# A change to a kernel

A Trainium2 kernel in Tile for eight cores. Each change is traced through the code before it is run; then its result is given, and at the end why.

## The inputs

From the reference program:

~~~python
D_MODEL = 1024
BATCH = 1
SEQ = 256
DEPTH = 2
N_A_LAYERS = DEPTH // 2
N_B_LAYERS = DEPTH - N_A_LAYERS
RMS_EPS = 1e-6
GATED_NORM_EPS = 1e-5
SSM_EXPAND = 2
SSM_D_INNER = SSM_EXPAND * D_MODEL
SSM_HEAD_DIM = 64
SSM_N_HEADS = SSM_D_INNER // SSM_HEAD_DIM
SSM_N_GROUPS = 8
SSM_D_STATE = 128
SSM_CONV = 4
SSM_CHUNK = 128
SSM_CONV_DIM = SSM_D_INNER + 2 * SSM_N_GROUPS * SSM_D_STATE
SSM_IN_DIM = SSM_D_INNER + SSM_CONV_DIM + SSM_N_HEADS
ATT_PATTERNS = ((128, 1), (512, 4), (2048, 16))
ATT_N_GROUPS = len(ATT_PATTERNS)
ATT_HEAD_DIM = 128
ATT_HEADS_PER_GROUP = 8
ATT_KV_HEADS_PER_GROUP = 2
ATT_Q_DIM = ATT_N_GROUPS * ATT_HEADS_PER_GROUP * ATT_HEAD_DIM
ATT_KV_DIM = ATT_N_GROUPS * ATT_KV_HEADS_PER_GROUP * ATT_HEAD_DIM
ATT_OUT_DIM = ATT_HEADS_PER_GROUP * ATT_HEAD_DIM
ROPE_DIM = ATT_HEAD_DIM // 4
ROPE_THETA = 500000.0
FFN_DIM = 2816
FFN_CONV = 3
kernel_name = 'yoco_mamba2_dilated_attn_hybrid'
~~~

The reference program's inputs, by name, type and shape, before any split over the cores:

~~~text
x: bfloat16 [1, 256, 1024]
a_norm: bfloat16 [1, 1024]
ssm_w_in: bfloat16 [1, 1024, 6176]
ssm_conv_w: bfloat16 [1, 4, 4096]
ssm_conv_b: bfloat16 [1, 4096]
ssm_dt_bias: bfloat16 [1, 32]
ssm_a_log: bfloat16 [1, 32]
ssm_d: bfloat16 [1, 32]
ssm_norm: bfloat16 [1, 2048]
ssm_w_out: bfloat16 [1, 2048, 1024]
kv_norm: bfloat16 [1024]
w_kv: bfloat16 [1024, 1536]
b_norm: bfloat16 [1, 1024]
att_w_q: bfloat16 [1, 1024, 3072]
att_w_o: bfloat16 [1, 1024, 1024]
ffn_norm: bfloat16 [2, 1024]
ffn_w_up: bfloat16 [2, 1024, 5632]
ffn_conv_w: bfloat16 [2, 3, 5632]
ffn_w_down: bfloat16 [2, 2816, 1024]
final_norm: bfloat16 [1024]
~~~

## The kernel

This version passes the check below.

~~~python
import numpy as np
import ml_dtypes
import concourse.bass as bass
import concourse.tile as tile
from concourse import mybir
BF = mybir.dt.bfloat16
F32 = mybir.dt.float32
F16 = mybir.dt.float16
U16 = mybir.dt.uint16
AF = mybir.ActivationFunctionType
ALU = mybir.AluOpType
ENG = mybir.EngineType
GRP = [list(range(8))]
S8 = ("core_a", "core_b", "hbm")
LNEXP = "natural_log_exp_and_others"
D = 1024
T = 256
FF = 2816
FC = 352
NEG = -1.0e30
SCALE = 128.0 ** -0.5
NJ = (128, 128, 96)
def input_shard_spec():
    return {
        "ssm_norm": (None, S8),
        "ssm_dt_bias": (None, S8),
        "ssm_a_log": (None, S8),
        "ssm_d": (None, S8),
        "ssm_w_out": (None, None, S8),
        "att_w_o": (None, None, S8),
        "ffn_w_down": (None, None, S8),
        "final_norm": (S8,),
    }
def _consts():
    p = np.arange(128)[:, None]
    f = np.arange(128)[None, :]
    neg = lambda ok: np.where(ok, 0.0, NEG)
    causal = f <= p
    upper = f >= p
    m4 = (p - f) % 4 == 0
    m16 = (p - f) % 16 == 0
    early = np.concatenate([(p == f), (p <= f), (p > f), neg(upper)], axis=1).astype(ml_dtypes.bfloat16)
    rt = np.zeros((128, 128))
    for i in range(16):
        rt[i + 16, i] = -1.0
        rt[i, i + 16] = 1.0
    late = np.concatenate(
        [neg(causal), neg(causal & m4), neg(causal & m16), neg(upper), neg(upper & m4), neg(upper & m16),
         neg(upper), neg(m4), neg(m16), neg(causal), neg(m4), neg(m16), rt],
        1,
    ).astype(ml_dtypes.bfloat16)
    inv = np.power(np.float32(500000.0), -np.arange(0, 32, 2, dtype=np.float32) / 32)
    ang = np.arange(T, dtype=np.float32)[None, :] * inv[:, None]
    cos = np.ones((32, T), np.float32)
    sin = np.zeros((32, T), np.float32)
    cos[0:16] = np.cos(ang)
    cos[16:32] = np.cos(ang)
    sin[0:16] = np.sin(ang)
    sin[16:32] = np.sin(ang)
    trig = np.concatenate([cos, sin], 1)
    flat = np.concatenate([np.ones((32, T)), np.zeros((32, T))], 1)
    trigs = np.stack([trig] * 6 + [flat] * 2 + [trig * SCALE]).astype(np.float16)
    sel = np.zeros((8, 128, 256), np.float32)
    for c in range(8):
        sel[c, :, (c // 4) * 128 : (c // 4) * 128 + 128] = np.eye(128)
    return early, late, trigs, sel.astype(np.float16)
def kernel(tc, ins, outs):
    from contextlib import ExitStack
    nc = tc.nc
    with ExitStack() as es:
        P = es.enter_context(tc.sbuf_pool(name="main", bufs=1))
        PS = es.enter_context(tc.psum_pool(name="ps", bufs=1))
        es.enter_context(tc.manual_schedule(engines={ENG.PE, ENG.Activation, ENG.DVE, ENG.Pool, ENG.SP}))
        _body(tc, nc, P, PS, ins, outs[0])
def _body(tc, nc, P, PS, ins, out):
    V, A, G, PE, SP = nc.vector, nc.scalar, nc.gpsimd, nc.tensor, nc.sync
    def sb(name, shape, dt=BF, **kw):
        return P.tile(shape, dt, name=name, **kw)
    def bank(name, shape, dt=F32, tag="mm"):
        return PS.tile(shape, dt, name=name, tag=tag, bufs={"mm": 4, "cv": 2, "sm": 2}[tag])
    def mm(o, l, r, s, e):
        PE.matmul(o, l, r, start=s, stop=e, skip_group_check=True)
    early_np, late_np, trig_np, sel_np = _consts()
    early_d = nc.inline_tensor(early_np, name="c_early")
    late_d = nc.inline_tensor(late_np, name="c_late")
    trig_d = nc.inline_tensor(trig_np, name="c_trig")
    sel_d = nc.inline_tensor(sel_np, name="c_sel")
    x_in = ins["x"]
    w_in = ins["ssm_w_in"]
    yall = [sb(f"yall{h}", [128, 8, 2, 128], F16) for h in range(2)]
    xal = {n: [sb(f"xal{n}{h}", [128, 8, 128], F16) for h in range(2)] for n in "abc"}
    hal = {i: [[sb(f"ha{i}{h}{j}", [NJ[j], 8, 128], F16) for j in range(3)] for h in range(2)] for i in range(2)}
    kval = [sb(f"kval{h}", [128, 8, 192], F16) for h in range(2)]
    oal = [sb(f"oal{h}", [128, 8, 128], F16) for h in range(2)]
    pal = [sb(f"pal{h}", [128, 8, 130], U16) for h in range(2)]
    recv = yall + [t for n in "abc" for t in xal[n]] + [t for i in range(2) for h in range(2) for t in hal[i][h]]
    recv += kval + oal + pal
    xt = sb("xt", [128, 2, D], tag="big0")
    ce = sb("ce", [128, 4, 128])
    A.dma_start(out=ce[:], in_=early_d[:].rearrange("p (a b) -> p a b", b=128))
    def load_x(t):
        SP.dma_start(out=xt[:, t, :], in_=x_in[0, t * 128 : t * 128 + 128, :])
    load_x(0)
    rowa = sb("rowa", [8, 128])
    G.dma_start(out=rowa[:], in_=ins["a_norm"][0, :].rearrange("(a b) -> a b", b=128))
    A.preload_act_table_set(LNEXP)
    pid = SP.partition_id()
    pidg = G.partition_id()
    def wcols(name, col, n, k=8):
        t = sb(name, [128, k, n], tag=name)
        SP.dma_start(
            out=t[:], in_=w_in[0, :, bass.ds(col, n)].rearrange("(k p) c -> p k c", p=128)
        )
        return t
    rows4 = sb("rows4", [4, 512])
    rown = sb("rown", [2, 128])
    brow = sb("brow", [1, 4, 128])
    h12 = sb("h12", [128, 3, 4])
    cw = ins["ssm_conv_w"][0].rearrange("t (s c) -> t s c", s=4)
    cbias = ins["ssm_conv_b"]
    for i, n in enumerate(("ssm_dt_bias", "ssm_a_log")):
        G.dma_start(out=h12[:, i, :], in_=ins[n][0:1, :].broadcast_to([128, 4]))
    G.dma_start(out=rows4[:, 256:512].rearrange("t (s c) -> t s c", s=2), in_=cw[:, 2:4, bass.ds(pidg * 128, 128)])
    G.dma_start(
        out=brow[:, 2:4, :],
        in_=cbias[0:1, :].rearrange("o (s c) -> o s c", s=4)[:, 2:4, bass.ds(pidg * 128, 128)],
    )
    G.dma_start(out=rows4[:, 0:256], in_=ins["ssm_conv_w"][0, :, bass.ds(pidg * 256, 256)])
    G.dma_start(out=brow[:, 0:2, :], in_=cbias[0:1, bass.ds(pidg * 256, 256)].rearrange("o (j c) -> o j c", c=128))
    G.dma_start(out=rown[:], in_=ins["ssm_norm"][0, :].rearrange("(j c) -> j c", c=128))
    G.dma_start(out=h12[:, 2, :], in_=ins["ssm_d"][0:1, :].broadcast_to([128, 4]))
    wB = wcols("wB", pid * 128 + 4096, 128)
    wdt = wcols("wdt", pid * 4 + 6144, 4)
    load_x(1)
    wC = wcols("wC", pid * 128 + 5120, 128)
    wxs = wcols("wxs", pid * 256 + 2048, 256)
    wz = wcols("wz", pid * 256, 256)
    rowb = sb("rowb", [32, 128])
    rowc = sb("rowc", [12, FC])
    SP.dma_start(
        out=rowc[:],
        in_=ins["ffn_conv_w"].rearrange("l t (g f) -> (l t g) f", g=2)[:, bass.ds(pid * FC, FC)],
    )
    for i, n in enumerate(("kv_norm", "b_norm")):
        src = ins[n][:] if n == "kv_norm" else ins[n][0, :]
        SP.dma_start(out=rowb[8 * i : 8 * i + 8, :], in_=src.rearrange("(a b) -> a b", b=128))
    SP.dma_start(out=rowb[16:32, :], in_=ins["ffn_norm"][:, :].rearrange("l (a b) -> (l a) b", b=128))
    xo = sb("xo", [128, 2, 128])
    SP.dma_start(
        out=xo[:], in_=x_in[0, :, bass.ds(pid * 128, 128)].rearrange("(t p) c -> p t c", p=128)
    )
    w_out = sb("w_out", [128, 16, 128])
    SP.dma_start(out=w_out[:], in_=ins["ssm_w_out"][0].rearrange("(k p) c -> p k c", p=128))
    wup = [sb(f"wup{i}", [128, 8, 2, FC]) for i in range(2)]
    wd = [sb("wd0", [128, 8, 2, 128]), None]
    wd2 = [sb("wd20", [96, 8, 128]), None]
    def gate(dst, src):
        V.tensor_copy(dst, src)
    def load_up(i, g, src=None):
        if src is not None:
            gate(wup[i][0:1, 0, g, 0:1], src)
        SP.dma_start(
            out=wup[i][:, :, g, :],
            in_=ins["ffn_w_up"][i, :, bass.ds(pid * FC + g * FF, FC)].rearrange("(k p) c -> p k c", p=128),
        )
    def load_down(i, src=None):
        dsrc = ins["ffn_w_down"][i].rearrange("(r q) c -> r q c", q=FC)
        if src is not None:
            gate(wd[i][0:1, 0, 0, 0:1], src)
            gate(wd2[i][0:1, 0, 0:1], src)
        SP.dma_start(
            out=wd[i][:], in_=dsrc[:, 0:256].rearrange("r (q two) c -> q r two c", two=2)
        )
        SP.dma_start(out=wd2[i][:], in_=dsrc[:, 256:FC].rearrange("r q c -> q r c"))
    load_up(0, 0)
    load_up(0, 1)
    ident, tri, stri, uneg = ce[:, 0, :], ce[:, 1, :], ce[:, 2, :], ce[:, 3, :]
    onesD = sb("onesD", [128, 128])
    V.memset(onesD[:], 1.0 / D)
    ones = sb("ones", [128, T])
    V.memset(ones[:], 1.0)
    u = sb("u", [128, 4, 3 + T], F16)
    V.memset(u[:, :, 0:3], 0.0)
    uf = [sb(f"uf{j}", [NJ[j], 2, 2 + T], F16) for j in range(3)]
    for j in range(3):
        V.memset(uf[j][:, :, 0:2], 0.0)
    identh = sb("identh", [128, 128], F16)
    V.tensor_copy(identh[:], ident)
    identf = sb("identf", [128, 128], F32)
    cc = None
    def warm(n):
        w = bank(f"warm{warm.i}", [128, 512], tag="cv")
        warm.i += 1
        for _ in range(n):
            mm(
                w[:].rearrange("p (a b) -> p a b", a=2), onesD[:], ones[:, None, :].broadcast_to([128, 2, T]), True, True
            )
    warm.i = 0
    eps6 = sb("eps6", [128, 1], F32)
    eps5 = sb("eps5", [128, 1], F32)
    V.memset(eps6[:], 1e-6)
    V.memset(eps5[:], 1e-5)
    lns = [sb(f"lns{i}", [128, 129], F32) for i in range(2)]
    def rsq(dst, src, eps, scale=1.0):
        lns.reverse()
        l = lns[0][:, 0 : src.shape[1]]
        A.activation(l, src, AF.Ln, bias=eps[:], scale=scale)
        A.activation(dst, l, AF.Exp, scale=-0.5)
    ssq = sb("ssq", [128, 2], F32)
    r0 = sb("r0", [128, 2], F32)
    junks = sb("junks", [128, 2, D], tag="big2")
    xT = sb("xT", [128, 8, T], F16, tag="xT")
    dgf = sb("dgf", [128, 2, 128], F16)
    rr = sb("rr", [128, T], F32)
    vt = sb("vt", [128, 16], F32)
    dg = sb("dg", [128, 4, 4, 128], tag="wF")
    tps = {}
    pj = {}
    cvp = {}
    H = [slice(0, 128), slice(128, 256)]
    def xsq(t):
        A.activation(junks[:, t, :], xt[:, t, :], AF.Square, scale=1.0 / 32, accum_out=ssq[:, t : t + 1])
    def xtrans(t):
        tps[t] = [bank(f"xtp{t}{b}", [128, 4, 128], BF) for b in range(2)]
        for k in range(8):
            PE.transpose(tps[t][k // 4][:, k % 4, :], xt[:, t, k * 128 : k * 128 + 128], ident)
    def xevac(t, nv):
        for k in range(nv):
            V.tensor_scalar(xT[:, k, H[t]], tps[t][k // 4][:, k % 4, :], an[:, k : k + 1], None, ALU.mult)
        for k in range(nv, 8):
            A.activation(xT[:, k, H[t]], tps[t][k // 4][:, k % 4, :], AF.Copy, scale=an[:, k : k + 1])
    def xnorm(t):
        rsq(r0[:, t : t + 1], ssq[:, t : t + 1], eps6)
        A.activation(dgf[:, t, :], ident, AF.Copy, scale=r0[:, t : t + 1])
    def rrow(t):
        rr_ps = bank(f"rr_ps{t}", [128, 128], tag="sm")
        mm(rr_ps[:], ones[:, 0:128], dgf[:, t, :], True, True)
        A.activation(rr[:, H[t]], rr_ps[:], AF.Copy)
    def taps(i0):
        vt_ps = bank(f"vt_ps{i0}", [128, 8], BF, tag="cv")
        for i in range(2):
            PE.transpose(
                vt_ps[:, i * 4 : i * 4 + 4], rows4[:, (i0 + i) * 128 : (i0 + i) * 128 + 128], ident[0:4, 0:4]
            )
        V.tensor_copy(vt[:, i0 * 4 : i0 * 4 + 8], vt_ps[:])
    def mk_dg(eng, i):
        for t in range(4):
            eng.tensor_scalar(dg[:, i, t, :], ident, vt[:, 4 * i + t : 4 * i + t + 1], None, ALU.mult)
    def proj(p, c, parts=(0, 1)):
        if 0 in parts:
            pj[p, c] = bank(f"pj{p}{c}", [128, 2, 128])
        for i in parts:
            w = [wxs[:, :, 0:128], wxs[:, :, 128:256], wB[:], wC[:], wz[:, :, 0:128], wz[:, :, 128:256]][2 * p + i]
            for k in range(8):
                mm(pj[p, c][:, i, :], w[:, k, :], xT[:, k, H[c]], k == 0, k == 7)
    def evac_u(p, c):
        dst = u[:, 2 * p : 2 * p + 2, 3 + c * 128 : 131 + c * 128] if p < 2 else zr[:, :, H[c]]
        V.tensor_tensor(dst, pj[p, c][:], rr[:, None, H[c]].broadcast_to([128, 2, 128]), ALU.mult)
    def conv(p, c):
        cvp[p, c] = ps = bank(f"cv{p}{c}", [128, 2, 128], tag="cv")
        for i in range(2):
            for t in range(4):
                mm(ps[:, i, :], dg[:, 2 * p + i, t, :], u[:, 2 * p + i, c * 128 + t : c * 128 + t + 128], t == 0, False)
            mm(ps[:, i, :], brow[:, 2 * p + i, :], ones[0:1, 0:128], False, True)
    sgt = {}
    def sig(*pcs):
        src = {}
        for pc in pcs:
            src[pc] = cvp[pc][:] if pc[0] < 2 else zr[:, :, H[pc[1]]]
            sgt[pc] = sb(f"sgm{pc[0]}{pc[1]}", [128, 2, 128], F32, tag="th", bufs=2)
        for pc in pcs:
            A.activation(sgt[pc][:], src[pc], AF.Relu, bias=c40[:])
        for pc in pcs:
            A.activation(sgt[pc][:], sgt[pc][:], AF.Exp, scale=-1.0, bias=c40[:])
        for pc in pcs:
            A.activation(sgt[pc][:], sgt[pc][:], AF.Ln, bias=1.0)
        for pc in pcs:
            A.activation(sgt[pc][:], sgt[pc][:], AF.Exp, scale=-1.0)
    def silu_out(p, c):
        src = cvp[p, c][:] if p < 2 else zr[:, :, H[c]]
        dst = act[:, 2 * p : 2 * p + 2, H[c]] if p < 2 else zs[:, :, H[c]]
        V.scalar_tensor_tensor(dst, sgt[p, c][:], 2.0, src, ALU.mult, ALU.mult)
    act = sb("act", [128, 4, T], F16)
    zs = sb("zs", [128, 2, T], F16)
    zr = sb("zr", [128, 2, T], F32, tag="zr")
    c40 = sb("c40", [128, 1], F32)
    V.memset(c40[:], 40.0)
    z4 = sb("z4", [128, 2, 4], F32)
    nab = sb("nab", [128, 2, 4], F32)
    e4 = sb("e4", [128, 2, 4], F32)
    l4 = sb("l4", [128, 2, 4], F32)
    ea = sb("ea", [128, 4], F32)
    dt = sb("dt", [128, 2, 4], F32)
    adt = sb("adt", [128, 2, 4], F16)
    nadt = sb("nadt", [128, 2, 4], F16)
    dt32 = sb("dt32", [128, 2, 4], F32)
    def dt_mm():
        dt_ps = bank("dt_ps", [128, 2, 4], tag="sm")
        for t in range(2):
            for k in range(8):
                mm(dt_ps[:, t, :], xT[:, k, H[t]], wdt[:, k, :], k == 0, k == 7)
        for t in range(2):
            V.scalar_tensor_tensor(z4[:, t, :], dt_ps[:, t, :], r0[:, t : t + 1], h12[:, 0, :], ALU.mult, ALU.add)
        V.scalar_tensor_tensor(nab[:], z4[:], -1.0, z4[:], ALU.mult, ALU.min)
        A.activation(e4[:], nab[:], AF.Exp)
        A.activation(ea[:], h12[:, 1, :], AF.Exp)
        A.activation(l4[:], e4[:], AF.Ln, bias=1.0)
    def dt_chain():
        V.scalar_tensor_tensor(dt[:], z4[:], 0.0, l4[:], ALU.max, ALU.add)
        V.scalar_tensor_tensor(
            adt[:], dt[:], -1.0, ea[:, None, :].broadcast_to([128, 2, 4]), ALU.mult, ALU.mult
        )
        V.tensor_scalar(nadt[:], adt[:], -1.0, None, ALU.mult)
        V.tensor_scalar(dt32[:], dt[:], 32.0, None, ALU.mult)
    wkv = sb("wkv", [128, 8, 192], tag="big1")
    wq = sb("wq", [128, 8, 3, 128], tag="big2")
    rt = sb("rt", [128, 128])
    sel = sb("sel", [128, 2, 128], F16)
    SP.dma_start(
        out=wkv[:, :, 0:128], in_=ins["w_kv"][:, bass.ds(pid * 128, 128)].rearrange("(k p) c -> p k c", p=128)
    )
    SP.dma_start(
        out=wkv[:, :, 128:192], in_=ins["w_kv"][:, bass.ds(pid * 64 + 1024, 64)].rearrange("(k p) c -> p k c", p=128)
    )
    def load_q(q, src=None):
        if src is not None:
            gate(wq[0:1, 0, q, 0:1], src)
        SP.dma_start(
            out=wq[:, :, q, :],
            in_=ins["att_w_q"][0, :, bass.ds(pid * 128 + q * 1024, 128)].rearrange("(k p) c -> p k c", p=128),
        )
    SP.dma_start(out=rt[:], in_=late_d[:, 1536:1664])
    SP.dma_start(out=sel[:], in_=sel_d[bass.ds(pid, 1)].rearrange("o p (a b) -> (o p) a b", b=128))
    warm(6)
    an_ps = bank("an_ps", [128, 8], BF, tag="sm")
    PE.transpose(an_ps[:], rowa[:], ident[0:8, 0:8])
    an = sb("an", [128, 8], F32)
    V.tensor_copy(an[:], an_ps[:])
    xsq(0)
    xtrans(0)
    xevac(0, 5)
    taps(2)
    warm(2)
    xnorm(0)
    mk_dg(V, 2)
    mk_dg(V, 3)
    proj(1, 0, (0,))
    rrow(0)
    xsq(1)
    xtrans(1)
    xevac(1, 5)
    xnorm(1)
    taps(0)
    mk_dg(G, 1)
    dt_mm()
    proj(1, 0, (1,))
    evac_u(1, 0)
    rrow(1)
    dD = sb("dD", [128, 2, 128])
    dcol = sb("dcol", [128, 2], F32)
    dk = sb("dk", [128, 2, 4, 128], F16, tag="wK")
    dd = sb("dd", [128, 4], F32)
    ebc = sb("ebc", [128, 4, 128], F16)
    dtd = sb("dtd", [128, 4], F32)
    def seg(c, full):
        sg = bank(f"sg{c}{full}", [128, 4, 128], tag="sm")
        if full:
            fl = sg[:].rearrange("p h s -> p (h s)")
            mm(fl, tri, nadt[:, c, :, None].broadcast_to([128, 4, 128]), True, False)
            mm(fl, ident, uneg[:, None, :].broadcast_to([128, 4, 128]), False, False)
        for h in range(4):
            mm(sg[:, h, :], adt[:, c, h : h + 1].broadcast_to([128, 128]), tri, not full, True)
        return sg
    xd = sb("xd", [128, 2, 256], F16)
    xds = sb("xds", [128, 256], F16)
    Bt = sb("Bt", [128, 128], F16)
    M = sb("M", [128, 2, 4, 128], F16, tag="wM")
    cbm = sb("cbm", [128, 2, 128], F16)
    st = sb("st", [128, 256], F16)
    CE = sb("CE", [128, 4, 128], F16)
    yg = sb("yg", [128, 2, T], F32, tag="wY")
    ysq = sb("ysq", [128, 2, T])
    yr = sb("yr", [128, T], F32)
    wn = sb("wn", [128, 2], F32)
    ysend = sb("ysend", [128, 2, 2, 128], F16)
    h4 = lambda ap: ap.rearrange("p (h q) -> p h q", q=64)
    dgu = [[sb(f"dgu{i}{j}", [NJ[j], 2, 3, NJ[j]]) for j in range(3)] for i in range(2)]
    vb = sb("vb", [128, 32], F32)
    vbh = sb("vbh", [128, 32])
    vf = sb("vf", [128, 3, 12], F32)
    def mk_dgu(eng, i, j, gs=(0, 1)):
        n = NJ[j]
        for g in gs:
            for t in range(3):
                c = vf[:n, j, (i * 3 + t) * 2 + g : (i * 3 + t) * 2 + g + 1]
                if eng is A:
                    A.activation(dgu[i][j][:, g, t, :], ident[:n, :n], AF.Copy, scale=c)
                else:
                    eng.tensor_scalar(dgu[i][j][:, g, t, :], ident[:n, :n], c, None, ALU.mult)
    def xpose(c):
        xp = bank(f"xp{c}", [128, 256], F16, tag="mm")
        for j in range(2):
            PE.transpose(xp[:, j * 128 : j * 128 + 128], act[:, j, c * 128 : c * 128 + 128], identh[:])
        xds_ops.append(xp)
    def xpose_mul(c):
        V.tensor_tensor(
            h4(xd[:, c, :]), h4(xds_ops[c][:]), dt32[:, c, :, None].broadcast_to([128, 4, 64]), ALU.mult
        )
    xds_ops = []
    def xds_out():
        if True:
            xp = xds_ops[0]
            V.tensor_tensor(h4(xds[:]), h4(xp[:]), dtd[:, :, None].broadcast_to([128, 4, 64]), ALU.mult)
    def small_cols():
        vb_ps = bank("vb_ps", [128, 32], BF, tag="sm")
        PE.transpose(vb_ps[:], rowb[:], ident[0:32, 0:32])
        vf_ps = bank("vf_ps", [128, 3, 12], BF, tag="sm")
        for j in range(3):
            n = NJ[j]
            src = rowc[:, j : j + 255 : 2] if j < 2 else rowc[:, 256:352]
            PE.transpose(vf_ps[:n, j, :], src, ident[0:12, 0:12])
        V.tensor_copy(vb[:], vb_ps[:])
        V.tensor_copy(vf[:, 0:2], vf_ps[:, 0:2])
        V.tensor_copy(vf[:96, 2], vf_ps[:96, 2])
        wn_ps = bank("wn_ps", [128, 2], BF, tag="sm")
        PE.transpose(wn_ps[:], rown[:], ident[0:2, 0:2])
        V.tensor_scalar(wn[:], wn_ps[:], 0.5, None, ALU.mult)
    def gmat(c):
        gp = bank(f"gp{c}", [128, 128], tag="cv")
        mm(gp[:], act[:, 2, H[c]], act[:, 3, H[c]], True, True)
        A.activation(cbm[:, c, :], gp[:], AF.Copy, scale=1.0 / 256)
    def mmul(c):
        V.tensor_tensor(M[:, c], dk[:, c], cbm[:, c, None, :].broadcast_to([128, 4, 128]), ALU.mult)
    conv(1, 0)
    dt_chain()
    cs_ps = bank("cs_ps", [128, 4], tag="sm")
    mm(cs_ps[:], stri, adt[:, 0, :], True, True)
    sg0 = seg(0, True)
    sig((1, 0))
    mk_dg(V, 0)
    for hh in range(2):
        V.tensor_scalar(
            dcol[hh * 64 : hh * 64 + 64, :],
            h12[hh * 64 : hh * 64 + 64, 2, :].rearrange("p (j h) -> p j h", h=2)[:, :, hh], 0.5, None, ALU.mult,
        )
    for j in range(2):
        G.tensor_scalar(dD[:, j, :], ident, dcol[:, j : j + 1], None, ALU.mult)
    proj(0, 0)
    evac_u(0, 0)
    A.activation(dd[:], cs_ps[:], AF.Exp)
    A.activation(dk[:, 0], sg0[:], AF.Exp)
    silu_out(1, 0)
    conv(0, 0)
    gmat(0)
    proj(1, 1)
    sig((0, 0))
    mmul(0)
    V.tensor_tensor(dtd[:], dt[:, 0, :], dd[:], ALU.mult)
    evac_u(1, 1)
    proj(2, 0)
    evac_u(2, 0)
    silu_out(0, 0)
    sig((2, 0))
    xpose(0)
    xpose_mul(0)
    small_cols()
    conv(1, 1)
    proj(0, 1)
    evac_u(0, 1)
    silu_out(2, 0)
    mk_dgu(G, 0, 0)
    clt = sb("clt", [128, 2048], tag="wxs")
    cl = clt[:, 0:1536].rearrange("p (a b) -> p a b", b=128)
    trigk = clt[:, 1536:2048].bitcast(F16).rearrange("p (a b) -> p a b", b=T)
    SP.dma_start(out=trigk[0:32], in_=trig_d[bass.ds(pid, 1)].rearrange("o p (a b) -> (o p) a b", b=T))
    trigq = sb("trigq", [128, 2, T], F16, tag="wC")
    SP.dma_start(out=trigq[0:32], in_=trig_d[8].rearrange("p (a b) -> p a b", b=T))
    for tr, v0 in ((trigq, SCALE), (trigk, 1.0)):
        for q0, qn in ((32, 32), (64, 64)):
            G.memset(tr[q0 : q0 + qn, 0, :], v0)
            G.memset(tr[q0 : q0 + qn, 1, :], 0.0)
    yp = {}
    def ymm(c):
        yp[c] = bank(f"yp{c}", [128, 2, 128])
        for j in range(2):
            mm(yp[c][:, j, :], dD[:, j, :], act[:, j, c * 128 : c * 128 + 128], True, False)
            for hh in range(2):
                h = 2 * j + hh
                o = yp[c][hh * 64 : hh * 64 + 64, j, :]
                mm(o, xd[:, c, h * 64 : h * 64 + 64], M[:, c, h, :], False, c == 0)
                if c == 1:
                    mm(o, st[:, h * 64 : h * 64 + 64], CE[:, h, :], False, True)
    def ygate(c):
        s = slice(c * 128, c * 128 + 128)
        V.tensor_tensor(yg[:, :, s], yp[c][:], zs[:, :, s], ALU.mult)
        V.tensor_tensor(ysq[:, :, s], yg[:, :, s], yg[:, :, s], ALU.mult)
        ys_ps = bank(f"ys{c}", [128, 128], tag="sm")
        for j in range(2):
            mm(ys_ps[:], onesD[:], ysq[:, j, s], j == 0, j == 1)
        return ys_ps
    ygw = sb("ygw", [128, 2, 2, 128], F32)
    def yout(c, ys_ps, mid=lambda: None):
        s = slice(c * 128, c * 128 + 128)
        for j in range(2):
            V.tensor_scalar(ygw[:, c, j, :], yg[:, j, s], wn[:, j : j + 1], None, ALU.mult)
        rsq(yr[:, s], ys_ps[:], eps5)
        mid()
        V.tensor_tensor(ysend[:, c], ygw[:, c], yr[:, None, s].broadcast_to([128, 2, 128]), ALU.mult)
    def scale_kv(ks):
        for k in ks:
            V.tensor_scalar(wkv[:, k].bitcast(F16), wkv[:, k], vb[:, k : k + 1], None, ALU.mult)
    def scale_q(ks, part):
        for k in ks:
            w = wq[:, k, 0:2] if part == 0 else wq[:, k, 2]
            A.activation(w.bitcast(F16), w, AF.Copy, scale=vb[:, 8 + k : 9 + k])
    sems = {}
    def send(key, dst, src, pat):
        sem = cc.sems[len(sems)]
        sems[key] = sem
        inc = cc.remote_dma_broadcast_einops(dst, src, remote_sem=sem, repeat=pat)
        cc.wait_inc(sem, inc, acquire=[dst])
    def scale_rows(w, base, ks=range(8), extra=1.0):
        for k in ks:
            if extra == 1.0:
                V.tensor_scalar(w[:, k].bitcast(F16), w[:, k], vb[:, base + k : base + k + 1], None, ALU.mult)
            else:
                V.tensor_scalar(w[:, k].bitcast(F16), w[:, k], vb[:, base + k : base + k + 1], extra, ALU.mult, ALU.mult)
    NS = 26
    coll = tc.collective(replica_groups=GRP, shared_outs=[t[:] for t in recv], sems=NS)
    cc = coll.__enter__()
    ymm(0)
    ys0 = ygate(0)
    conv(0, 1)
    sig((1, 1), (0, 1))
    sg1 = seg(1, True)
    proj(2, 1)
    xds_out()
    yout(0, ys0, lambda: evac_u(2, 1))
    send("y0", yall[0][:], ysend[:, 0], "R p j t -> S p R j t")
    silu_out(1, 1)
    silu_out(0, 1)
    bp = bank("bp", [128, 128], F16, tag="cv")
    PE.transpose(bp[:], act[:, 2, 0:128], identh[:])
    gmat(1)
    A.activation(Bt[:], bp[:], AF.Copy)
    xpose(1)
    sge = seg(1, False)
    A.activation(dk[:, 1], sg1[:], AF.Exp)
    A.activation(ebc[:], sge[:], AF.Exp)
    xpose_mul(1)
    mmul(1)
    st_ps = bank("st_ps", [128, 256], tag="cv")
    mm(st_ps[:], Bt[:], xds[:], True, True)
    A.activation(st[:], st_ps[:], AF.Copy, scale=0.125)
    sig((2, 1))
    V.tensor_tensor(CE[:], ebc[:], act[:, 3, None, 128:256].broadcast_to([128, 4, 128]), ALU.mult)
    silu_out(2, 1)
    load_q(0, ysend[0:1, 0, 0, 0:1])
    load_q(1, ysend[0:1, 0, 0, 0:1])
    def scale_up1(i, k, eng):
        w = wup[i][:, k, 1, :]
        c = vb[:, 16 + 8 * i + k : 17 + 8 * i + k]
        if eng is A:
            A.activation(w.bitcast(F16), w, AF.Copy, scale=c)
        else:
            eng.tensor_scalar(w.bitcast(F16), w, c, None, ALU.mult)
    for k in range(4, 8):
        scale_up1(0, k, A)
    mk_dgu(G, 0, 1, (0,))
    ymm(1)
    xo_ps = bank("xo_ps", [128, T], BF, tag="sm")
    for t in range(2):
        PE.transpose(xo_ps[:, t * 128 : t * 128 + 128], xo[:, t, :], ident)
    ys1 = ygate(1)
    scale_rows(wup[0][:, :, 0, :], 16, range(0, 3))
    yout(1, ys1, lambda: scale_rows(wup[0][:, :, 0, :], 16, range(3, 6)))
    send("y1", yall[1][:], ysend[:, 1], "R p j t -> S p R j t")
    scale_rows(wup[0][:, :, 0, :], 16, range(6, 8))
    for k in range(4):
        scale_up1(0, k, V)
    scale_kv(range(0, 3))
    res = [sb(f"res0{h}", [128, 128], F32) for h in range(2)]
    for h in range(2):
        A.activation(res[h][:], xo_ps[:, h * 128 : h * 128 + 128], AF.Copy)
    mk_dgu(A, 0, 1, (1,))
    mk_dgu(A, 0, 2)
    wo = sb("wo", [128, 8, 128], tag="wz")
    fnw = sb("fnw", [128, 128])
    def resid(h, ps, res, tag, sc=1.0):
        xs = sb(f"xs_{tag}{h}", [128, 128], F16)
        V.scalar_tensor_tensor(xs[:], ps[:], sc, res[h][:], ALU.mult, ALU.add)
        send(f"x{tag}{h}", xal[tag][h][:], xs[:], "R p t -> S p R t")
        new = sb(f"res_{tag}{h}", [128, 128], F32)
        V.scalar_tensor_tensor(new[:], ps[:], sc, res[h][:], ALU.mult, ALU.add)
        res[h] = new
        return xs
    def outproj(h):
        op = bank(f"op{h}", [128, 128])
        for k in range(16):
            mm(op[:], w_out[:, k, :], yall[h][:, k // 2, k % 2, :], k == 0, k == 15)
        return resid(h, op, res, "a")
    def squares(x, tag):
        sq = sb(f"sq_{tag}", [128, 8, 128], tag="sq", bufs=2)
        A.activation(sq[:, 0:3], x[:, 0:3], AF.Square)
        V.tensor_tensor(sq[:, 3:8], x[:, 3:8], x[:, 3:8], ALU.mult)
        return sq
    def row_rms(sq, tag):
        ss = bank(f"ss_{tag}", [128, 128], tag="sm")
        for k in range(8):
            mm(ss[:], onesD[:], sq[:, k, :], k == 0, k == 7)
        r = sb(f"r_{tag}", [128, 128], F32)
        rsq(r[:], ss[:], eps6)
        return r
    srt = sb("srt", [128, 9, 128], F32, tag="wF")
    class Ffn:
        def __init__(self, i, h, x):
            self.i, self.h, self.x = i, h, x
            self.t = f"f{i}{h}"
            self.ps, self.g = {}, {}
            self.w = wup[i].bitcast(F16)
        def sq(self):
            self.s = squares(self.x, self.t)
        def rms(self):
            self.r = row_rms(self.s, self.t)
        def up(self, j):
            n = NJ[j]
            self.ps[j] = ps = bank(f"up{self.t}{j}", [128, 2, 128])
            for g in range(2):
                for k in range(8):
                    mm(ps[:n, g], self.w[:, k, g, j : j + 255 : 2] if j < 2 else self.w[:, k, g, 256:FC], self.x[:, k, :], k == 0, k == 7)
        def evac(self, j):
            n = NJ[j]
            o = 2 + self.h * 128
            V.tensor_tensor(
                uf[j][:, :, o : o + 128], self.ps[j][:n], self.r[:n, None, :].broadcast_to([n, 2, 128]), ALU.mult
            )
        def cv(self, j):
            n = NJ[j]
            o = self.h * 128
            cp = bank(f"fc{self.t}{j}", [128, 2, 128], tag="cv")
            for g in range(2):
                for t in range(3):
                    mm(cp[:n, g], dgu[self.i][j][:, g, t, :], uf[j][:, g, o + t : o + t + 128], t == 0, t == 2)
            ix = (3 * self.h + j) % 3
            r = srt[:n, ix, :]
            gc = srt[:n, 6 + ix, :]
            gv = srt[:n, 3 + ix, :]
            V.tensor_scalar(gc, cp[:n, 0], -40.0, None, ALU.max)
            A.activation(r, gc, AF.Exp, scale=-1.0)
            A.activation(r, r, AF.Ln, bias=1.0)
            A.activation(r, r, AF.Exp, scale=-1.0)
            V.scalar_tensor_tensor(gv, cp[:n, 1], 1.0 / 16, gc, ALU.mult, ALU.mult)
            self.g[j] = (gv, r)
        def fin(self, j):
            gv, r = self.g[j]
            hs = sb(f"hs{self.t}{j}", [NJ[j], 128], F16)
            V.tensor_tensor(hs[:], gv, r, ALU.mult)
            send(f"h{self.t}{j}", hal[self.i][self.h][j][:], hs[:], "R p t -> S p R t")
            return hs
    def ffn_pair(i, a, x, slot=lambda n, g=None: None):
        b = Ffn(i, 1, x[1])
        a.up(0)
        a.rms()
        a.up(1)
        a.evac(0)
        a.up(2)
        a.evac(1)
        slot(0)
        b.sq()
        a.evac(2)
        a.cv(0)
        b.up(0)
        a.cv(1)
        a.fin(0)
        b.rms()
        a.cv(2)
        a.fin(1)
        slot(1)
        b.up(1)
        b.evac(0)
        h = a.fin(2)
        slot(2, h)
        b.up(2)
        b.evac(1)
        b.cv(0)
        b.evac(2)
        b.cv(1)
        b.fin(0)
        b.cv(2)
        b.fin(1)
        b.fin(2)
    def down(i, h):
        dn = bank(f"dn{i}{h}", [128, 128])
        n = 0
        for j in range(3):
            for r in range(8):
                w = wd[i][:, r, j, :] if j < 2 else wd2[i][:, r, :]
                mm(dn[:], w, hal[i][h][j][:, r, :], n == 0, n == 23)
                n += 1
        return dn
    xs0 = outproj(0)
    load_q(2, xs0[0:1, 0:1])
    scale_kv(range(3, 8))
    scale_q(range(0, 3), 0)
    fa = Ffn(0, 0, xal["a"][0])
    fa.sq()
    warm(4)
    xs1 = outproj(1)
    scale_q(range(3, 7), 0)
    load_down(0, xs1[0:1, 0:1])
    gate(cl[0:1, 0, 0:1], xs1[0:1, 0:1])
    SP.dma_start(out=cl, in_=late_d[:, 0:1536].rearrange("p (a b) -> p a b", b=128))
    mk_dgu(G, 1, 0)
    mk_dgu(G, 1, 1, (0,))
    def slot0(n, g=None):
        if n == 0:
            scale_q((7,), 0)
        if n == 2:
            gate(wo[0:1, 0, 0:1], g[0:1, 0:1])
            SP.dma_start(out=wo[:], in_=ins["att_w_o"][0].rearrange("(k p) c -> p k c", p=128))
    ffn_pair(0, fa, xal["a"], slot0)
    for h in range(2):
        dn = down(0, h)
        xs = resid(h, dn, res, "b", 16.0)
    load_up(1, 0, xs[0:1, 0:1])
    scale_q(range(8), 1)
    mk_dgu(G, 1, 1, (1,))
    mk_dgu(G, 1, 2, (0,))
    k_own = sb("k_own", [128, 2, 192], F16)
    kT = sb("kT", [128, 2, 3, 128], F16, tag="wM")
    qT = sb("qT", [128, 2, 3, 128], F16, tag="wK")
    v = sb("v", [128, 2, 384], F16, tag="wY")
    xb = xal["b"]
    rk = {}
    st_ = {}
    def att_kv(h, sq):
        kp = bank(f"kp{h}", [128, 128])
        vp = bank(f"vp{h}", [128, 64])
        for k in range(8):
            mm(kp[:], wkv[:, k, 0:128].bitcast(F16), xb[h][:, k, :], k == 0, k == 7)
        for k in range(8):
            mm(vp[:], xb[h][:, k, :], wkv[:, k, 128:192].bitcast(F16), k == 0, k == 7)
        ss = bank(f"ss_at{h}", [128, 129], tag="sm")
        for k in range(8):
            mm(ss[:, 0:128], onesD[:], sq[:, k, :], k == 0, k == 7)
        for k in range(8):
            mm(ss[:, 128:129], sq[:, k, :], onesD[:, 0:1], k == 0, k == 7)
        r = sb(f"r_at{h}", [128, 129], F32)
        rsq(r[:], ss[:], eps6)
        rk[h] = (kp, vp, r)
    def att_kv2(h):
        kp, vp, r = rk[h]
        s = slice(h * 128, h * 128 + 128)
        rck = sb(f"rck{h}", [128, 2, 128], F32)
        V.tensor_tensor(rck[:], trigk[:, :, s], r[:, None, 0:128].broadcast_to([128, 2, 128]), ALU.mult)
        tk = sb(f"tk{h}", [128, 2, 128], F16)
        V.tensor_tensor(tk[:], kp[:, None, :].broadcast_to([128, 2, 128]), rck[:], ALU.mult)
        A.activation(k_own[:, h, 128:192], vp[:], AF.Copy, scale=r[:, 128:129])
        rk[h] = (tk, r)
    def att_kv3(h):
        tk, r = rk[h]
        ro = bank(f"rok{h}", [128, 128], tag="cv")
        mm(ro[:], ident, tk[:, 0, :], True, False)
        mm(ro[:], rt, tk[:, 1, :], False, True)
        A.activation(k_own[:, h, 0:128], ro[:], AF.Copy)
        send(f"k{h}", kval[h][:], k_own[:, h, :], "R p t -> S p R t")
    def att_q(h, gs):
        s = slice(h * 128, h * 128 + 128)
        n = len(gs)
        qp = bank(f"qp{h}{n}", [128, n, 128])
        for i, g in enumerate(gs):
            for k in range(8):
                mm(qp[:, i, :], wq[:, k, g, :].bitcast(F16), xb[h][:, k, :], k == 0, k == 7)
        if h not in st_:
            st_[h] = sb(f"tq{h}", [128, 2, 3, 128], F16)
        for i in range(2):
            V.tensor_tensor(
                st_[h][:, i, gs[0] : gs[0] + n], qp[:], trigq[:, i, None, s].broadcast_to([128, n, 128]), ALU.mult
            )
    def att_q2(h):
        tq = st_[h]
        ro = bank(f"roq{h}", [128, 3, 128], tag="cv")
        mm(ro[:], ident, tq[:, 0], True, False)
        mm(ro[:], rt, tq[:, 1], False, True)
        V.tensor_tensor(qT[:, h], ro[:], rk[h][1][:, None, 0:128].broadcast_to([128, 3, 128]), ALU.mult)
    def att_sel(h):
        kh = kval[h][:, 0:6, 0:128].rearrange("p (g s) t -> p g s t", s=2)
        vh = kval[h][:, :, 128:192].rearrange("p (g s f) d -> p g s f d", g=2, s=2)
        kp = bank(f"ks{h}", [128, 3, 128], tag="sm")
        for s in range(2):
            mm(kp[:], sel[:, s, :], kh[:, :, s, :], s == 0, s == 1)
        A.activation(kT[:, h], kp[:], AF.Copy)
        vp = bank(f"vs{h}", [128, 3, 128], tag="sm")
        for s in range(2):
            mm(vp[:, 0, :], kval[h][:, 6 + s, 0:128], sel[:, s, :], s == 0, s == 1)
        for g in range(2):
            for s in range(2):
                mm(vp[:, 1 + g, :], sel[:, s, :], vh[:, g, s], s == 0, s == 1)
        A.activation(v[:, h, :], vp[:].rearrange("p g d -> p (g d)"), AF.Copy)
    def flat(ap):
        return ap.rearrange("p g s -> p (g s)")
    X = mybir.AxisListType.X
    mx = sb("mx", [128, 4], F32)
    pT = [sb(f"pT{i}", [128, 3, 128], F16) for i in range(3)]
    dgm = sb("dgm", [128, 2, 128])
    def mask_diag(ps, tr):
        mm(flat(ps[:]), ident, flat(cl[:, 3:6, :] if tr else cl[:, 0:3, :]), True, False)
    def mask_off(ps, tr):
        mm(flat(ps[:]), ident, flat(cl[:, 9:12, :] if tr else cl[:, 6:9, :]), True, False)
    def scores(name, hq, hk, tr, tag):
        ps = bank(name, [128, 3, 128], tag=tag)
        (mask_diag if hq == hk else mask_off)(ps, tr)
        for g in range(3):
            a, b = qT[:, hq, g, :], kT[:, hk, g, :]
            mm(ps[:, g, :], b if tr else a, a if tr else b, False, True)
        return ps
    def scale_up0(ks, eng):
        for k in ks:
            w = wup[1][:, k, 0, :]
            if eng is A:
                A.activation(w.bitcast(F16), w, AF.Copy, scale=vb[:, 24 + k : 25 + k])
            else:
                V.tensor_scalar(w.bitcast(F16), w, vb[:, 24 + k : 25 + k], None, ALU.mult)
    def maxdiag(h, cols, ncol):
        m = mx[:, cols : cols + 1]
        if ncol == 2:
            V.tensor_tensor(m, m, mx[:, cols + 1 : cols + 2], ALU.max)
        V.tensor_scalar(dgm[:, h, :], ident, m, -1.0, ALU.mult, ALU.mult)
    def sub_exp(ps, h, dst):
        mm(flat(ps[:]), ones[:, 0:128], dgm[:, h, None, :].broadcast_to([128, 3, 128]), False, True)
        A.activation(dst[:], ps[:], AF.Exp)
    def av(h, parts):
        ov = bank(f"ov{h}", [128, 2, 128])
        n = len(parts) * 3
        for which in (1, 0):
            i = 0
            for hk, p in parts:
                for g in range(3):
                    l = v[:, hk, g * 128 : g * 128 + 128] if which == 0 else ones[:, 0:128]
                    mm(ov[:, which, :], l, p[:, g, :], i == 0, i == n - 1)
                    i += 1
            if which == 1:
                ld = sb(f"ld{h}", [128, 128], F32)
                rd = sb(f"rd{h}", [128, 128], F32)
                A.activation(ld[:], ov[:, 1, :], AF.Ln)
                A.activation(rd[:], ld[:], AF.Exp, scale=-1.0)
        os_ = sb(f"osend{h}", [128, 128], F16)
        V.tensor_tensor(os_[:], ov[:, 0, :], rd[:], ALU.mult)
        send(f"o{h}", oal[h][:], os_[:], "R p t -> S p R t")
        return os_
    sqs = [squares(xb[h], f"at{h}") for h in range(2)]
    att_kv(0, sqs[0])
    att_kv2(0)
    att_kv(1, sqs[1])
    att_kv2(1)
    att_kv3(0)
    att_q(0, (0, 1))
    att_kv3(1)
    load_up(1, 1, k_own[0:1, 1, 0:1])
    mk_dgu(G, 1, 2, (1,))
    for k in range(5):
        scale_up1(1, k, G)
    scale_up0(range(0, 3), A)
    att_q(1, (0, 1))
    att_q(0, (2,))
    att_q2(0)
    att_q(1, (2,))
    att_q2(1)
    att_sel(0)
    scale_up0(range(3, 6), V)
    s00 = scores("s00", 0, 0, False, "mm")
    t00 = scores("t00", 0, 0, True, "cv")
    V.tensor_reduce(mx[:, 0:1], flat(s00[:]), X, ALU.max)
    maxdiag(0, 0, 1)
    att_sel(1)
    s10 = scores("s10", 1, 0, False, "mm")
    s11 = scores("s11", 1, 1, False, "mm")
    scale_up0(range(6, 8), V)
    sub_exp(t00, 0, pT[0])
    V.tensor_reduce(mx[:, 1:2], flat(s10[:]), X, ALU.max)
    V.tensor_reduce(mx[:, 2:3], flat(s11[:]), X, ALU.max)
    maxdiag(1, 1, 2)
    t10 = scores("t10", 1, 0, True, "cv")
    t11 = scores("t11", 1, 1, True, "sm")
    os0 = av(0, [(0, pT[0])])
    sub_exp(t10, 1, pT[1])
    sub_exp(t11, 1, pT[2])
    os1 = av(1, [(0, pT[1]), (1, pT[2])])
    for k in range(5, 8):
        scale_up1(1, k, V)
    warm(0)
    for h in range(2):
        ao = bank(f"ao{h}", [128, 128])
        for k in range(8):
            mm(ao[:], wo[:, k, :], oal[h][:, k, :], k == 0, k == 7)
        xs = resid(h, ao, res, "c")
    wd[1] = sb("wd1", [128, 8, 2, 128], tag="big0")
    wd2[1] = sb("wd21", [96, 8, 128], tag="wB")
    load_down(1, xs[0:1, 0:1])
    SP.dma_start(out=fnw[:], in_=ins["final_norm"][None, :].broadcast_to([128, 128]))
    V.tensor_copy(identf[:], ident)
    rt_ps = bank("rt_ps", [128, 2, 128], tag="sm")
    fc = Ffn(1, 0, xal["c"][0])
    fc.sq()
    ffn_pair(1, fc, xal["c"])
    for t in range(2):
        PE.transpose(rt_ps[:, t, :], res[t][:], identf[:])
    rtk = sb("rtk", [128, 2, 128], F32)
    V.tensor_copy(rtk[:], rt_ps[:])
    xf = sb("xf", [128, 2, 128], F32)
    pay = sb("pay", [128, 2, 130], U16)
    junk = sb("junk", [128, 128])
    fr = sb("fr", [128, 2], F32)
    fss = sb("fss", [128, 2], F32)
    ob = sb("ob", [128, 2, 8, 128], tag="xT")
    def fin(t):
        fp = bank(f"fin{t}", [128, 128])
        n = 0
        for j in range(3):
            for r_ in range(8):
                w = wd[1][:, r_, j, :] if j < 2 else wd2[1][:, r_, :]
                mm(fp[:], hal[1][t][j][:, r_, :], w, n == 0, n == 23)
                n += 1
        V.scalar_tensor_tensor(xf[:, t, :], fp[:], 16.0, rtk[:, t, :], ALU.mult, ALU.add)
        A.activation(junk[:], xf[:, t, :], AF.Square, scale=1.0 / 32, accum_out=pay[:, t, 128:130].bitcast(F32))
        V.tensor_tensor(pay[:, t, 0:128].bitcast(BF), xf[:, t, :], fnw[:], ALU.mult)
        send(f"p{t}", pal[t][:], pay[:, t, :], "R p t -> S p R t")
    def emit(t):
        V.tensor_reduce(fss[:, t : t + 1], pal[t][:, :, 128:130].bitcast(F32).rearrange("p r t -> p t r"), X, ALU.add)
        rsq(fr[:, t : t + 1], fss[:, t : t + 1], eps6)
        V.tensor_scalar(ob[:, t, 0:5], pal[t][:, 0:5, 0:128].bitcast(BF), fr[:, t : t + 1], None, ALU.mult)
        A.activation(ob[:, t, 5:8], pal[t][:, 5:8, 0:128].bitcast(BF), AF.Copy, scale=fr[:, t : t + 1])
        rows_ = out[0, t * 128 : t * 128 + 128, :]
        SP.dma_start(out=rows_[:, 0:640], in_=ob[:, t, 0:5].rearrange("p r c -> p (r c)"))
        (A if t else SP).dma_start(out=rows_[:, 640:1024], in_=ob[:, t, 5:8].rearrange("p r c -> p (r c)"))
    fin(0)
    fin(1)
    coll.__exit__(None, None, None)
    emit(0)
    emit(1)
~~~

## The check

Each version is built for the chip and then run in the instruction-level simulator with its race detector on. The run must end, and the outputs must be finite and agree with the reference within bounds. A version can fail by a data race, a semaphore race, a deadlock, NaN or inf, wrong values, a read of memory that it has not written, or a refusal by the build. The simulator fills memory that was never written with NaN and refuses most reads of bytes that still belong to an earlier tile. Tile gives a tile its slot at its first write; tiles of one tag take their slots in the order in which the code first writes them, while other ready work may be reordered; a deadlock over slots is found when the kernel is built. The race detector takes semaphore waits and drains, with what follows from them, as order. Queue order serves between TensorE's matmuls and transposes, except in the row-tile case below; on another engine it does not order a compute instruction's write after an earlier compute instruction's read, whatever the distance. It also counts as data races, when nothing orders them, two engines on one PSUM bank and 32-partition quadrant, reads included; two matmuls from different row tiles of one tiling mode into one bank and quadrant; and two Pool instructions in which different Q7 cores both read or both write the same 16 partitions, the cores being counted from each operand's start partition. A wait on an engine's compute instruction covers its earlier compute instructions. Most reads of SBUF or PSUM bytes last written under another tensor's name are refused, padding included.

## Change 1, to the kernel above

~~~diff
--- before.py
+++ after.py
@@ -106,6 +106,7 @@
     A.preload_act_table_set(LNEXP)
     pid = SP.partition_id()
     pidg = G.partition_id()
+    pida = A.partition_id()
     def wcols(name, col, n, k=8):
         t = sb(name, [128, k, n], tag=name)
         SP.dma_start(
@@ -120,10 +121,10 @@
     cbias = ins["ssm_conv_b"]
     for i, n in enumerate(("ssm_dt_bias", "ssm_a_log")):
         G.dma_start(out=h12[:, i, :], in_=ins[n][0:1, :].broadcast_to([128, 4]))
-    G.dma_start(out=rows4[:, 256:512].rearrange("t (s c) -> t s c", s=2), in_=cw[:, 2:4, bass.ds(pidg * 128, 128)])
-    G.dma_start(
+    A.dma_start(out=rows4[:, 256:512].rearrange("t (s c) -> t s c", s=2), in_=cw[:, 2:4, bass.ds(pida * 128, 128)])
+    A.dma_start(
         out=brow[:, 2:4, :],
-        in_=cbias[0:1, :].rearrange("o (s c) -> o s c", s=4)[:, 2:4, bass.ds(pidg * 128, 128)],
+        in_=cbias[0:1, :].rearrange("o (s c) -> o s c", s=4)[:, 2:4, bass.ds(pida * 128, 128)],
     )
     G.dma_start(out=rows4[:, 0:256], in_=ins["ssm_conv_w"][0, :, bass.ds(pidg * 256, 256)])
     G.dma_start(out=brow[:, 0:2, :], in_=cbias[0:1, bass.ds(pidg * 256, 256)].rearrange("o (j c) -> o j c", c=128))
@@ -338,20 +339,19 @@
     V.tensor_copy(an[:], an_ps[:])
     xsq(0)
     xtrans(0)
-    xevac(0, 5)
+    xevac(0, 4)
+    warm(3)
+    xnorm(0)
+    proj(1, 0, (0,))
+    warm(1)
+    xtrans(1)
     taps(2)
-    warm(2)
-    xnorm(0)
     mk_dg(V, 2)
     mk_dg(V, 3)
-    proj(1, 0, (0,))
     rrow(0)
     xsq(1)
-    xtrans(1)
-    xevac(1, 5)
+    xevac(1, 4)
     xnorm(1)
-    taps(0)
-    mk_dg(G, 1)
     dt_mm()
     proj(1, 0, (1,))
     evac_u(1, 0)
@@ -432,12 +432,26 @@
     def mmul(c):
         V.tensor_tensor(M[:, c], dk[:, c], cbm[:, c, None, :].broadcast_to([128, 4, 128]), ALU.mult)
     conv(1, 0)
+    taps(0)
+    mk_dg(G, 1)
+    sig((1, 0))
     dt_chain()
+    mk_dg(V, 0)
+    proj(0, 0)
+    evac_u(0, 0)
     cs_ps = bank("cs_ps", [128, 4], tag="sm")
     mm(cs_ps[:], stri, adt[:, 0, :], True, True)
     sg0 = seg(0, True)
-    sig((1, 0))
-    mk_dg(V, 0)
+    silu_out(1, 0)
+    A.activation(dd[:], cs_ps[:], AF.Exp)
+    A.activation(dk[:, 0], sg0[:], AF.Exp)
+    conv(0, 0)
+    gmat(0)
+    sig((0, 0))
+    proj(2, 0)
+    mmul(0)
+    evac_u(2, 0)
+    V.tensor_tensor(dtd[:], dt[:, 0, :], dd[:], ALU.mult)
     for hh in range(2):
         V.tensor_scalar(
             dcol[hh * 64 : hh * 64 + 64, :],
@@ -445,28 +459,12 @@
         )
     for j in range(2):
         G.tensor_scalar(dD[:, j, :], ident, dcol[:, j : j + 1], None, ALU.mult)
-    proj(0, 0)
-    evac_u(0, 0)
-    A.activation(dd[:], cs_ps[:], AF.Exp)
-    A.activation(dk[:, 0], sg0[:], AF.Exp)
-    silu_out(1, 0)
-    conv(0, 0)
-    gmat(0)
-    proj(1, 1)
-    sig((0, 0))
-    mmul(0)
-    V.tensor_tensor(dtd[:], dt[:, 0, :], dd[:], ALU.mult)
-    evac_u(1, 1)
-    proj(2, 0)
-    evac_u(2, 0)
     silu_out(0, 0)
     sig((2, 0))
     xpose(0)
     xpose_mul(0)
-    small_cols()
-    conv(1, 1)
-    proj(0, 1)
-    evac_u(0, 1)
+    proj(1, 1)
+    evac_u(1, 1)
     silu_out(2, 0)
     mk_dgu(G, 0, 0)
     clt = sb("clt", [128, 2048], tag="wxs")
@@ -529,28 +527,33 @@
     coll = tc.collective(replica_groups=GRP, shared_outs=[t[:] for t in recv], sems=NS)
     cc = coll.__enter__()
     ymm(0)
+    proj(0, 1)
+    conv(1, 1)
     ys0 = ygate(0)
+    evac_u(0, 1)
+    sig((1, 1))
+    small_cols()
+    xds_out()
+    yout(0, ys0, lambda: silu_out(1, 1))
+    send("y0", yall[0][:], ysend[:, 0], "R p j t -> S p R j t")
     conv(0, 1)
-    sig((1, 1), (0, 1))
+    bp = bank("bp", [128, 128], F16, tag="sm")
+    PE.transpose(bp[:], act[:, 2, 0:128], identh[:])
+    sig((0, 1))
+    A.activation(Bt[:], bp[:], AF.Copy)
     sg1 = seg(1, True)
     proj(2, 1)
-    xds_out()
-    yout(0, ys0, lambda: evac_u(2, 1))
-    send("y0", yall[0][:], ysend[:, 0], "R p j t -> S p R j t")
-    silu_out(1, 1)
+    evac_u(2, 1)
     silu_out(0, 1)
-    bp = bank("bp", [128, 128], F16, tag="cv")
-    PE.transpose(bp[:], act[:, 2, 0:128], identh[:])
+    A.activation(dk[:, 1], sg1[:], AF.Exp)
     gmat(1)
-    A.activation(Bt[:], bp[:], AF.Copy)
     xpose(1)
     sge = seg(1, False)
-    A.activation(dk[:, 1], sg1[:], AF.Exp)
     A.activation(ebc[:], sge[:], AF.Exp)
-    xpose_mul(1)
-    mmul(1)
     st_ps = bank("st_ps", [128, 256], tag="cv")
     mm(st_ps[:], Bt[:], xds[:], True, True)
+    mmul(1)
+    xpose_mul(1)
     A.activation(st[:], st_ps[:], AF.Copy, scale=0.125)
     sig((2, 1))
     V.tensor_tensor(CE[:], ebc[:], act[:, 3, None, 128:256].broadcast_to([128, 4, 128]), ALU.mult)
~~~

### Trace

1. The diff, hunk by hunk.
 - `pida = A.partition_id()` is new.
 - The DMAs into `rows4[:, 256:512]` and `brow[:, 2:4, :]` move from G to A.
 - Prologue: `xevac(.., 5)` becomes 4. `proj(1, 0, (0,))` and `xtrans(1)` move ahead of `taps(2)`. `taps(0)` and `mk_dg(G, 1)` leave. Banks touched are "mm", "cv", "sm".
 - After `conv(1, 0)`: `taps(0)`, `mk_dg(G, 1)`, `sig((1, 0))`, `mk_dg(V, 0)`, `proj(0, 0)`, then `cs_ps`, `sg0`, `conv(0, 0)`, `gmat(0)`, `proj(2, 0)`.
 - Next hunk: the old block goes, with `small_cols()`, `conv(1, 1)`, `proj(0, 1)`, `evac_u(0, 1)`. `proj(1, 1)` and `evac_u(1, 1)` take that place.
 - After the collective is entered: `proj(0, 1)`, `conv(1, 1)`, `sig((1, 1))`, `small_cols()` and so on. `bp` changes tag from "cv" to "sm".

2. Moved DMAs. Are the bytes in place before use? `rows4[:, 256:512]` is read by `taps(2)` (i = 2, 3, columns 256 to 511), and `brow[:, 2:4]` by `conv(1, ..)`. Both are written by A under the same names, earlier in the code, with the same slices and an offset of `pida * 128` in place of `pidg * 128`. A plain load from ACT is an HWDGE copy, with no cast here. Tile adds the semaphore waits. This closes.

3. Prologue banks. The "mm" sequence is xtp00, xtp01, pj10, xtp10, xtp11. The fifth needs a slot back; xtp00 is read by V (k = 0..3) and xtp01 by A (k = 4..7), both in `xevac(0, 4)` ahead of `xtrans(1)`. `pj10` gets half 0 early and half 1 after `dt_mm()`. The second half's start flag clears the written bits of the bank, but the Trainium skill's PSUM page says bits are cleared and data is not, and half 0 has finished its group by then. `evac_u(1, 0)` then reads both halves, with `rr[:, H[0]]` from `rrow(0)`.
 "cv" runs warm0, warm1, warm2, vt_ps2, cv10, vt_ps0, cv00, gp0. cv00 and gp0 need cv10 and vt_ps0 back; `silu_out(1, 0)` and the V copy in `taps(0)` both stand earlier. No cycle.

4. Tap matrices. `conv(1, 0)` reads `dg` indices 2 and 3, built by `mk_dg(V, 2)` and `mk_dg(V, 3)` from `vt[:, 8:16]`, written by `taps(2)`. `conv(0, 0)` reads indices 0 and 1, built after `taps(0)` fills `vt[:, 0:8]`. Closed by code order.

5. Middle block. `dd` and `dk[:, 0]` are written before `mmul(0)` and `dtd`. `dcol` and then `dD` precede `ymm(0)`. The "th" slots run sgm10, sgm00, sgm20. The third needs sgm10, whose last read is `silu_out(1, 0)`, earlier in the code. Closed.

6. Does anything still standing between the old and the new place of `small_cols()` read what it writes? It is the only writer of `vb`, `vf` and `wn`:
 `V.tensor_copy(vf[:, 0:2], vf_ps[:, 0:2])`, `V.tensor_copy(vf[:96, 2], vf_ps[:96, 2])`, `V.tensor_copy(vb[:], vb_ps[:])`, and `V.tensor_scalar(wn[:], wn_ps[:], 0.5, None, ALU.mult)`.
 The new order at the old place is `proj(1, 1)`, `evac_u(1, 1)`, `silu_out(2, 0)`, `mk_dgu(G, 0, 0)`. That last line is unchanged context.
 By hand, `mk_dgu(G, 0, 0)` has i = 0, j = 0, n = 128, gs = (0, 1). Its first trip, g = 0 and t = 0, takes `vf[:128, 0, 0:1]`; a middle trip, g = 0 and t = 2, takes `vf[:128, 0, 4:5]`; the last, g = 1 and t = 2, takes `vf[:128, 0, 5:6]`. Each is the scalar operand of `G.tensor_scalar(dgu[0][0][:, g, t, :], ident[:128, :128], c, None, ALU.mult)`.

7. Is `vf` written anywhere ahead of that? `vf = sb("vf", [128, 3, 12], F32)` only creates the tile, under a tag of its own with no memset. The only writes are the two in `small_cols()`, now after `coll.__enter__()`, `ymm(0)`, `ygate(0)` and `sig((1, 1))`. Tile draws read-after-write edges from earlier writes in the code, and at `mk_dgu(G, 0, 0)` there is none. The later V copy into `vf` becomes a write after a read, so nothing can bring the copy ahead of the Pool reads. All six reads meet unwritten bytes, on every schedule.

8. The other outputs of `small_cols()`. `wn` is first read in `yout(0, ..)`, after the new call. `vb` is first read by `scale_up1(0, k, A)`, later still. Only `vf` is hit.

9. `clt` has tag "wxs" and is first written by the `trigk` DMA, now ahead of `proj(0, 1)`, which still reads `wxs`. Could that close a cycle? The SP DMA and the G memsets of `trigk` wait for `proj(0, 1)`. PE reaches it through `proj(1, 1)` and `ymm(0)`, which need `dD`, `xd`, `M` and `act`, all from work ahead of the blocked lines. No edge leads back, so this delays SP and G. `trigq` on "wC" follows `proj(1, 1)`, the last reader of `wC`.

10. "sm" after the move: ys0, vb_ps, vf_ps, wn_ps, bp, sg1, sge over two slots. If vf_ps takes ys0's slot, PE waits for `rsq` in `yout(0, ..)` on A. A reaches it after `sig((1, 1))`, whose input cv11 PE has already issued. V holds nothing that this `rsq` needs. No cycle. `bp` is evacuated into `Bt` before `sg1` and `sge`.

11. Weighing. The bank orders and the late read of `wxs` close. The read of `vf` by `mk_dgu(G, 0, 0)` is certain and precedes any effect of its values. Unwritten memory holds NaN, which would spread through `dgu[0][0]` into the FFN conv, but the read itself is met first. The forecast is a failure on a read of memory never written.

Verdict before the run: it reads memory that it has not written, or goes out of bounds (chance of passing: 3 in 100).

### Result

The version read memory that it had not written, or went out of bounds.

~~~text
concourse.bass_interp.WorkerFailure: Worker process crashed during simulation: 1 (exit code 1), 2 (exit code 1), 3 (exit code 1), 4 (exit code 1), 5 (exit code 1), 6 (exit code 1), 7 (exit code 1), 8 (exit code 1)
Worker 1 raised RuntimeError: Attempt to read data for sbuf tensor vf_377 (id: 115) accessed memory that's uninitialized
(The other workers' errors are in this exception's `raised`, and on stderr.)
~~~

## Trying a fix

Steps 6 and 7 found it: `vf_377` in worker 1's message is `vf`, read by `mk_dgu(G, 0, 0)` before the moved `small_cols()` writes it. The reader has to follow its producer; moving it preserves the change's new order on PE, ACT and DVE.

~~~diff
--- before.py
+++ after.py
@@ -467,5 +467,4 @@
     evac_u(1, 1)
     silu_out(2, 0)
-    mk_dgu(G, 0, 0)
     clt = sb("clt", [128, 2048], tag="wxs")
     cl = clt[:, 0:1536].rearrange("p (a b) -> p a b", b=128)
@@ -534,4 +533,5 @@
     sig((1, 1))
     small_cols()
+    mk_dgu(G, 0, 0)
     xds_out()
     yout(0, ys0, lambda: silu_out(1, 1))
~~~

All six scalar reads now follow both V copies into `vf`, and `dgu[0][0]` is still built long before the first FFN conv. No tile, bank or byte is added. The Pool queue runs the six instructions after the `trigk` memsets and before the first send, and `small_cols()` waits for none of them. What remains is a fault that the early stop hid, such as the late `wxs` reads or the new PSUM orders; both trace cleanly. Chance of passing: 87 in 100.

The patched version passed the check.

The run confirms that the build accepts the new Pool order and that the check passes; the patched version was not run on a chip. The patch cures the fault: the reads of `vf` now have an earlier write to wait for. It gives up building `dgu[0][0]` before the `trigk` and `trigq` memsets. Putting the call of `small_cols()` back above `mk_dgu(G, 0, 0)` at its old place would also give these reads an earlier write, but would undo part of the change; that version was not run.

## Why change 1 failed

Tile draws a dependency only from an access already traced, so a write that stands later in the code cannot supply an earlier read. Before the change, `small_cols()` stood above `mk_dgu(G, 0, 0)`, and that order alone protected it.

A chip would be harmed, by the code: Pool would scale `ident` by leftover bytes, so the first layer's FFN conv taps would be wrong for 128 of each core's 352 channels per half. Not run on a chip.

The trace in hindsight. The forecast was right. Steps 6 and 7 decided it, and they hold.

The patched version keeps the new bank orders and the late `wxs` reads of steps 3, 9 and 10, so those closings held in the simulator.

To carry over. When a change moves a helper that fills several tiles to a later place, list each tile it writes and check every reader between the old and the new place, unchanged lines included.
